# Two-layer transformer block with retention, windowed attention and routed experts

A Trainium2 kernel in raw Bass, and a series of changes to it. Each change is traced through the code, then its result is given.

Each of the two layers projects the normalised rows to queries, keys and values, scores the heads, mixes the result back into `h` and runs routed experts; layer 0 also has four retention items. For every head, PE writes scores to a PSUM bank, `head_max` on DVE moves them with the mask into a `prob` buffer, `exponentials` on ACT works in place, Pool multiplies by the reciprocal sum, `turn_p` on PE transposes, and `values` multiplies by `v_sb`. The `prob` buffers rotate over `PROBS` places inside `ring`, whose twelve units also hold input weights, `qT`, `kT`, output weights and expert weights at different times. Every engine has its own instruction stream, so the order between engines comes from counted semaphores such as `s_done`, `s_out`, `den_ready`, `p_ready` and `p_turned`. The sync queue loads a unit again only after waits that mark the end of its earlier use.

## The inputs

The reference program's inputs, by name, type and shape:

~~~text
x: float32 [1, 256, 1024]
mix_norm_even: float32 [1, 1024]
w_in_even: float32 [1, 1024, 3072]
w_out_even: float32 [1, 1024, 1024]
mix_norm_odd: float32 [1, 1024]
w_in_odd: float32 [1, 1024, 3072]
w_out_odd: float32 [1, 1024, 1024]
ffn_norm: float32 [2, 1024]
w_router_group: float32 [2, 1024, 4]
b_router_group: float32 [2, 4]
w_router_expert: float32 [2, 1024, 32]
b_router_expert: float32 [2, 32]
w_expert_gate: float32 [2, 32, 1024, 512]
w_expert_up: float32 [2, 32, 1024, 512]
w_expert_down: float32 [2, 32, 512, 1024]
final_norm: float32 [1024]
~~~

## The kernel

This version passes the check below. Parts that the changes do not touch are left out, as marked.

~~~python
from contextlib import ExitStack
import numpy as np
import concourse.bass as bass
from concourse import mybir
F32 = mybir.dt.float32
F32R = mybir.dt.float32r
I32 = mybir.dt.int32
U32 = mybir.dt.uint32
ALU = mybir.AluOpType
ACT = mybir.ActivationFunctionType
AX = mybir.AxisListType
P = 128
D = 1024
SEQ = 256
T = SEQ // P
C = D // P
LAYERS = 2
HEAD = 64
NW = 6
HEADS = (8, 16)
RET = 4
ROTATED = (3, 4)
BLOCKS = ((0, 1, 3, 5, 2, 4), (0, 1, 2, 3, 4, 5))
MIX_ORDER = ((0, 1, 4, 5, 6, 7, 2, 3), tuple(range(D // P)))
MIX_EARLY = {1: (0,), 2: (1,), 3: (2, 3)}
MIX_PART = (0, 1, 2, 3, 0, 1, 2, 0)
MIX_WAITS = {(0, 4): 1, (0, 5): 2, (0, 6): 3, (0, 7): 5, (1, 3): 4}
MIX_PARTS = 5
MIX_BEGUN, MIX_TAIL, MIX_LATE = 4, 2, 4
MIX_TURNS = ((0, 0), (0, 1), (0, 2), (0, 3), (0, 4), (0, 5), (0, 6), (1, 0), (0, 7), (1, 1), (1, 2), (1, 3),
             (1, 4), (1, 5), (1, 6), (1, 7))
MIX_TURN = {at: i for i, at in enumerate(MIX_TURNS)}
LOGITS_AT = 5
RG = 3
ROTATE_AT = (4, 6)
TURN_AT = (4, 6)
COPY_AT = (6, 8)
PARTS = 4
LAG = 4
PROBS = 6
EXPERTS = 32
GROUPS = 4
SLOTS = 32
GE = 4
GROUPS_OF = EXPERTS // GE
AHEAD = 2
HID = 512
UNITS = 12
PAIR_AT = (0, 2, 4, 6)
DOWN_AT = (8, 9, 10, 11)
KT_AT, QT_AT = 6, 7
HEADS_AT = 8
W_OUT_AT = (9, 10)
SPLIT_AT = 10
MIX_AT = 11
QUARTER = D // 4
MAX_ROUNDS = SEQ // SLOTS
EPS = 1e-6
FAR = 3.0e38
UNIT = 4096
CONST_WIDTHS = (
# ... lines 62 to 67 left out
KEPT_CONSTS = 3 * P + 40 + 3 * T * HEAD
HEAD_CONSTS = T * HEAD + 3 * P
CONST_AT = {}
# ... lines 71 to 74 left out
CONST_COLS = _at
def shape_constants():
    f = np.float32
    out = np.zeros((P, CONST_COLS), f)
    def put(name, a):
        at, w = CONST_AT[name]
        out[:, at:at + w] = np.asarray(a, f).reshape(P, w)
# ... lines 82 to 85 left out
    put("iota", np.tile(np.arange(33), (P, 1)))
    put("limits", np.tile(np.arange(1, MAX_ROUNDS) * SLOTS, (P, 1)))
# ... lines 88 to 90 left out
    def windows(dist):
        n = np.zeros(dist.shape)
        for window, dil in ((128, 1), (512, 4), (2048, 16)):
            n += (dist >= 0) & (dist % dil == 0) & (dist // dil <= window // dil)
        return n
# ... lines 96 to 119 left out
    def __init__(self, eng, sem, base=0):
        self.eng, self.sem, self.base, self.n = eng, sem, base, 0
    def link(self, ins):
        self.n += 1
        ins.then_inc(self.sem, 1)
        self.eng.wait_ge(self.sem, self.base + self.n)
def group_no(r, g):
    return r * GROUPS_OF + g
def expert_no(r, g, k):
    return r * EXPERTS + g * GE + k
GATE_STEPS = 4
SILU_LINKS = 3
def build(nc, x, mix_even, w_in_even, w_out_even, mix_odd, w_in_odd, w_out_odd, ffn_norm,
# ... lines 133 to 136 left out
    with ExitStack() as ctx:
        def sb(name, shape, dt=F32):
            return ctx.enter_context(nc.sbuf_tensor(name, shape, dt))
        def sem(name):
            return ctx.enter_context(nc.semaphore(name))
        def sems(name, n):
            return [sem(f"{name}{i}") for i in range(n)]
        def sb_at(name, shape, offset, dt):
            return nc.alloc_sbuf_tensor_at(name, shape, dt, offset=offset)
        def next_place():
            return -(-nc.sbuf_base // 32) * 32
        ring_at = next_place()
        ring = sb("ring", [P, UNITS, UNIT])
        h = sb("h", [P, T, D])
        xn_at = next_place()
# ... lines 152 to 162 left out
        psum = [ctx.enter_context(nc.psum_tensor(f"bank{i}", [P, 512], F32)) for i in range(8)]
        def const(name, *shape):
            at, w = CONST_AT[name]
            if name in ("ret_cos", "mask0"):
                v = ring[:, HEADS_AT, UNIT - HEAD_CONSTS + at - KEPT_CONSTS:UNIT - HEAD_CONSTS + at - KEPT_CONSTS + w]
            elif name == "mask1":
                v = ring[:, HEADS_AT, UNIT - w:UNIT]
            elif name == "decay":
                v = ring[:, MIX_AT, UNIT - w:UNIT]
            else:
                v = cst[:, at:at + w]
            if len(shape) == 2:
                v = v.rearrange("p (a b) -> p a b", a=shape[0])
            return v
# ... lines 177 to 187 left out
        mix_first = sb_at("mix_first", [P, C // 2, 512], xn_at, F32R)
        mix_last = sb_at("mix_last", [P, C // 2, 512], ring_at + 4 * W_OUT_AT[0] * UNIT, F32R)
        def mix_high(n, i):
            if n == 0 and MIX_PART[i] < 3:
                return mix_parts[:, MIX_PART[i], :]
            return mix_first[:, i, :] if i < C // 2 else mix_last[:, i - C // 2, :]
        h_low = sb_at("h_low", [P, C, SEQ], ring_at + 4 * MIX_AT * UNIT, F32R)
        h_high = sb_at("h_high", [P, C, SEQ], ring_at + 4 * (QT_AT * UNIT + 2048), F32R)
        split = sb_at("split", [P, PARTS, 2, 512], ring_at + 4 * SPLIT_AT * UNIT, F32R)
        w_high = [split[:, b, 0, :] for b in range(PARTS)]
        w_low = [split[:, b, 1, :] for b in range(PARTS)]
        qT = ring[:, QT_AT, 0:2048].rearrange("p (a s) -> p a s", a=8)
        kT = ring[:, KT_AT, 0:2048].rearrange("p (a s) -> p a s", a=8)
        probT = [xn[:, 384 * i:384 * i + 384] for i in range(4)]
        v_sb = ring[:, HEADS_AT, 0:2048].rearrange("p (t d) -> p t d", t=T)
        prob = [ring[:, HEADS_AT if i < 4 else KT_AT, 2048 + 384 * (i % 4):2048 + 384 * (i % 4) + 384]
                for i in range(PROBS)]
        rg = ring[:, KT_AT, 3072:4096].rearrange("p (t d) -> p t d", t=T)
        o_ret = ring[:, MIX_AT, 2048:3072].rearrange("p (t d) -> p t d", t=T)
        xT = scratch[:, 0:1024].rearrange("p (c s) -> p c s", c=C)
        hT = [xT, ring[:, W_OUT_AT[0], 2048:2048 + D].rearrange("p (c s) -> p c s", c=C)]
        onehot = scratch[:, 1024:1280].rearrange("p (t k s) -> p t k s", t=T, k=GE)
        eg = scratch[:, 1280:1408]
        gu = scratch[:, 1408:1664]
        hid = scratch[:, 1664:1792]
        h_flat = h[:, :, :].rearrange("p t d -> p (t d)")
        gated = [h_flat[:, 256 * i:256 + 256 * i].rearrange("p (t b s) -> p t b s", t=T, b=4) for i in range(GE)]
        gatedT = h_flat[:, 1024:1280]
        hidT = [h_flat[:, 1280 + 128 * i:1408 + 128 * i] for i in range(GE)]
        y_sb = h_flat[:, 1792:2048]
        acc = [psum[q][:, :].rearrange("p (t n) -> p t n", t=T) for q in range(4)]
        masked = scratch[:, 1280:1344].rearrange("p (t e) -> p t e", t=T)
        chosen = scratch[:, 1344:1472].rearrange("p (t c e) -> p t c e", t=T, c=2)
        lf = scratch[:, 1472:1536].rearrange("p (t e) -> p t e", t=T)
        gain_row = ring[:, 0, 0:D]
        sumsq, var, rstd, newt = (small[:, 2 * i:2 * i + 2] for i in range(4))
        den = small[:, 8:40].rearrange("p (h t) -> p h t", t=T)
# ... lines 225 to 333 left out
        dve_moe = sems("dve_moe", LAYERS)
        n_ret = [RET, 0]
        n_items = [n_ret[l] + HEADS[l] for l in range(LAYERS)]
        n_rot = [ROTATED[l] * T for l in range(LAYERS)]
        def turn_bank(ph, t, q):
            return psum[4 + 2 * t + q if ph % 2 == 0 else 2 * (1 - t) + q]
        def score_bank(l, m):
            return psum[m % 2 if l == 0 or m // 2 % 2 == 0 else 6 + m % 2]
        def mix_bank(n, t):
            return psum[t if n == 0 else 6 + t]
        block = ctx.enter_context(nc.Block())
        @block.sync
        def _(sp):
            gate_rows = w_gate.rearrange("l e (p c) n -> (l e) p (c n)", c=C)
            up_rows = w_up.rearrange("l e (p c) n -> (l e) p (c n)", c=C)
            down_rows = w_down.rearrange("l e (p j) n -> (l e) p (j n)", p=P)
            def load_pair(l, row, k):
                unit = PAIR_AT[k]
                sp.dma_start(ring[:, unit, :], gate_rows[row]).then_inc(pair_arrived[l][k], 16)
                sp.dma_start(ring[:, unit + 1, :], up_rows[row]).then_inc(pair_arrived[l][k], 16)
            def load_down(l, row, b):
                sp.dma_start(ring[:, DOWN_AT[b], :], down_rows[row]).then_inc(down_arrived[l][b], 16)
            def load_first(l):
                for k in range(GE - 1):
                    if k == 2:
                        sp.wait_ge(proj_done[l], T * NW)
                        load_w_out(l, 1)
                    else:
                        sp.wait_ge(proj_done[l], 2 * T * (k + 1))
                    load_pair(l, l * EXPERTS + k, k)
                sp.wait_ge(p_turned[l], HEADS[l])
                if l == 0:
                    sp.wait_ge(ret_normed, T)
                load_pair(l, l * EXPERTS + GE - 1, GE - 1)
                sp.wait_ge(pair_done[l], HEADS[l] // 2)
                load_down(l, l * EXPERTS, 0)
                sp.wait_ge(mixed, 2 * T * l + T * 2)
                for k in range(2, GE):
                    load_down(l, l * EXPERTS + k, k)
                sp.wait_ge(logits_done, T * (l + 1))
                load_down(l, l * EXPERTS + 1, 1)
            def next_pair(l, free, expert, k):
                sp.wait_ge(gate_up_done[l], free + 1)
                load_pair(l, l * EXPERTS + expert, k)
            def next_down(l, free, expert, b):
                sp.wait_ge(down_done[l], free + 1)
                load_down(l, l * EXPERTS + expert, b)
            def load_rest(l, r):
                def step(e, at, k):
                    next_down(l, e, at + GE, k)
                    next_pair(l, e + AHEAD, at + (GE + AHEAD), (k + AHEAD) % GE)
# ... lines 385 to 389 left out
            def load_across(l, r):
                for k in range(6):
                    e = r * EXPERTS + k - 6
                    next_down(l, e, EXPERTS - AHEAD + k if k < AHEAD else k - AHEAD, (k + AHEAD) % GE)
                    next_pair(l, e + AHEAD, k, k % GE)
            def load_w_out(l, n):
                sp.dma_start(ring[:, W_OUT_AT[n], :].rearrange("p (c n) -> p c n", c=C),
                             w_out[l][0].rearrange("(c p) n -> p c n", p=P)[:, :, 512 * n:512 * n + 512])\
                  .then_inc(w_arrived[6 + n], 16)
# ... lines 399 to 402 left out
            def load_gain(i, g):
                if i == 2:
                    sp.dma_start(gains[:, i, :], g.rearrange("(c p) -> p c", c=C),
                                 allow_slow_non_contiguous=True).then_inc(gain_loaded[i], 16)
                else:
                    sp.dma_start(gains[:, i, :], g.rearrange("(p c) -> p c", c=C)).then_inc(gain_loaded[i], 16)
            load_gain(0, mix[0][0])
            more = None
            for l in range(LAYERS):
                w_in_v = w_in[l][0].rearrange("(c p) n -> p c n" if l else "(p c) n -> p c n", c=C)
                for j in range(NW):
                    if l:
                        sp.wait_ge(gate_up_done[l - 1], expert_no(more, GROUPS_OF - 1, j // 2) + 1)
                    b = BLOCKS[l][j]
                    block, source = ring[:, j, :].rearrange("p (c n) -> p c n", c=C), w_in_v[:, :, 512 * b:512 * b + 512]
                    if j == 0:
                        for i, begun in enumerate(w_begun):
# ... lines 420 to 466 left out
        def _(pool):
            pool.memset(half_exp, -0.5).then_inc(pow_ready, 1)
            pool.wait_ge(pow_ready, 1)
            def rsqrt_norm(ph):
                for t in range(T):
                    pool.wait_ge(var_ready, T * ph + t + 1)
                    pool.tensor_tensor(rstd[:, t:t + 1], var[:, t:t + 1], half_exp[:, 0:1], ALU.pow).then_inc(pow_ready, 1)
            def gates(l):
                steps = 0
                def step(ins):
                    nonlocal steps
                    steps += 1
                    ins.then_inc(gate_steps, 1)
                    pool.wait_ge(gate_steps, GATE_STEPS * l + steps)
                e, by = gv[:, 4:6], gv[:, 8:10]
                weight = gv[:, 10:14].rearrange("p (t c) -> p t c", t=T)
                pool.wait_ge(first_gates, l + 1)
                step(pool.tensor_tensor(weight[:, :, 0], by, const("ones")[:, 0:T], ALU.mult))
                step(pool.tensor_tensor(weight[:, :, 1], by, e, ALU.mult))
                step(pool.tensor_tensor(gterm[:], chosen, weight.unsqueeze(3).broadcast_to([P, T, 2, EXPERTS]),
                                        ALU.mult))
                step(pool.tensor_tensor(gate[:, :, 0:EXPERTS], gterm[:, :, 0, :], gterm[:, :, 1, :], ALU.add))
                assert steps == GATE_STEPS
            for l in range(LAYERS):
                rsqrt_norm(2 * l)
                for m in range(HEADS[l]):
                    if l == 0 and m == 3:
                        pool.wait_ge(ret_var, 1)
                        pool.tensor_tensor(rrstd, rvar, half_exp[:, 0:1].broadcast_to([P, 8]),
                                           ALU.pow).then_inc(ret_pow, 1)
                    pool.wait_ge(den_ready[l], m + 1)
                    b = prob[(n_ret[l] + m) % PROBS].rearrange("p (b s) -> p b s", b=3)
                    pool.tensor_tensor(b, b, rden[:, m, :].unsqueeze(2).broadcast_to([P, 3, P]), ALU.mult)\
                        .then_inc(p_ready[l], 1)
                rsqrt_norm(2 * l + 1)
                gates(l)
            pool.wait_ge(var_ready, T * (2 * LAYERS + 1))
            pool.tensor_tensor(rstd, var, half_exp, ALU.pow).then_inc(pow_ready, T)
        @block.scalar
        def _(act):
            def square(ph, t, half):
                if ph % 2:
                    unused = mix_bank(1, t)[:, :] if half else ring[:, W_OUT_AT[0], 3072 + 512 * t:3584 + 512 * t]
                else:
                    unused = xn_t[:, t, 512 * half:512 * half + 512]
                act.activation(unused, h[:, t, 512 * half:512 * half + 512],
                               ACT.Square, accum_out=sq[:, t, half:half + 1]).then_inc(squared, 1)
            def copy_qkT(l, s):
                act.wait_ge(rot_turned[l], s + 1)
                j, t = divmod(s, T)
                src = psum[4 + s % 2][:, :].rearrange("p (a s) -> p a s", a=4)
                cols = slice(P * t, P * t + P)
                if l == 0:
                    q_pairs, k_pairs = (((0, 4), None), (None, (0, 4)), ((4, 2), (4, 2)))[j]
                else:
                    q_pairs, k_pairs = (((0, 4), None), ((4, 4), None), (None, (0, 4)), (None, (4, 4)))[j]
                if q_pairs:
                    a, n = q_pairs
                    last = act.copy(qT[:, a:a + n, cols], src[:, 0:n, :])
                if k_pairs:
                    a, n = k_pairs
                    last = act.copy(kT[:, a:a + n, cols], src[:, 4 - n:4, :])
                last.then_inc(qkT_ready[l], 1)
            def exponentials(l, m):
                act.wait_ge(s_out[l], m + 1)
                b = prob[(n_ret[l] + m) % PROBS]
                for t, cols in ((0, slice(0, P)), (1, slice(P, 3 * P))):
                    last = act.activation(b[:, cols], b[:, cols], ACT.Exp, bias=negm[:, m, t:t + 1], scale=-1.0,
                                          accum_out=den[:, m, t:t + 1])
                last.then_inc(exp_done[l], 1)
            def copy_pT(l, m):
                act.wait_ge(p_turned[l], m + 1)
                if m >= 4:
                    act.wait_ge(pair_done[l], (m - 4) // 2 + 1)
                act.copy(probT[m % 4], psum[2 + m % 2][:, 0:3 * P])\
                    .then_inc(pT_odd[l] if m % 2 else pT_even[l], 1)
            def copy_oT(l, a):
                act.wait_ge(pair_done[l], a + 1)
                act.copy(o_high[:, a, :], psum[4 + a % 2][:, 0:SEQ]).then_inc(oT_high, 1)
            def split_mix(l, n, i):
                c = MIX_ORDER[l][i]
                if i == 0:
                    act.wait_ge(w_arrived[6 + n], 16 * (l + 1))
                if (n, i) in MIX_WAITS:
                    act.wait_ge(mix_part_used, l * MIX_PARTS + MIX_WAITS[n, i])
                if n and i == 0:
                    act.wait_ge(pair_done[l], HEADS[l] // 2)
                if n and i == C // 2:
                    act.wait_ge(mixed, 2 * T * l + T)
                act.copy(mix_high(n, i), ring[:, W_OUT_AT[n], 512 * c:512 * c + 512]).then_inc(mix_high_ready, 1)
            def silu_inputs(l, e, first=False):
                act.wait_ge(gate_up_done[l], e + 1)
                if not first:
                    act.wait_ge(hid_ready[l], e)
                act.activation(eg, psum[6][:, 0:P], ACT.Exp, scale=-1.0)
                act.copy(gu, psum[6][:, 0:2 * P]).then_inc(gate_up_out[l], 1)
            def finish_expert(l, e):
                act.wait_ge(gated_turned[l], e + 1)
                act.copy(gatedT, psum[7][:, 0:SEQ]).then_inc(gatedT_ready[l], 1)
                act.wait_ge(down_done[l], e + 1)
                act.copy(y_sb, psum[4][:, 0:QUARTER]).then_inc(y_ready[l], 1)
            def group(l, r, g, last=False):
                for k in range(GE):
                    e = expert_no(r, g, k)
                    if last and l == LAYERS - 1 and k == 0:
                        act.wait_ge(gate_up_done[l], e + 1)
                        act.dma_start(gain_row, final_norm.partition_broadcast(P)).then_inc(fin_loaded, 16)
                    finish_expert(l, e)
                    if not last or k < GE - AHEAD:
                        silu_inputs(l, e + AHEAD)
            def split_hT(l, q):
                for t in range(T):
                    act.wait_ge(h_turned, 4 * (2 * l) + 2 * q + t + 1)
                    act.copy(h_high[:, 4 * q:4 * q + 4, P * t:P * t + P],
                             turn_bank(2 * l, t, q)[:, :].rearrange("p (a s) -> p a s", a=4)).then_inc(h_high_ready, 1)
            def split_chunks(l, j, first_c, last_c):
                for c in range(first_c, last_c):
                    u = C * j + c
                    if j == 0 and c in (0, 2):
                        act.wait_ge(w_begun[c // 2], 16 * (l + 1))
                    elif c in (0, C // 2):
                        act.wait_ge(w_arrived[j], 16 * (l + 1))
                    if u >= PARTS:
# ... lines 590 to 609 left out
            for l in range(LAYERS):
# ... lines 611 to 644 left out
                for i in range(HEADS[l] + LAG + 4):
# ... lines 646 to 651 left out
                    if l == 0 and i == HEADS[l] + 2:
                        for t in range(T):
                            act.wait_ge(ret_turned, t + 1)
                            act.copy(o_high[:, 4:8, P * t:P * t + P],
                                     psum[6 + t][:, :].rearrange("p (a s) -> p a s", a=4)).then_inc(retT_high, 1)
                    if 0 <= i - HEADS[l] - 3 < MIX_TAIL:
                        split_mix(l, *MIX_TURNS[MIX_BEGUN + i - HEADS[l] - 3])
                for at in MIX_TURNS[MIX_BEGUN + MIX_TAIL:]:
                    split_mix(l, *at)
                def turned_out(t, q):
                    act.wait_ge(h_turned, 4 * (2 * l + 1) + 2 * q + t + 1)
                    act.copy(hT[t][:, 4 * q:4 * q + 4, :],
                             turn_bank(2 * l + 1, t, q)[:, :].rearrange("p (a s) -> p a s", a=4)).then_inc(hT_copied, 1)
# ... lines 665 to 715 left out
        def _(pe):
            def keep_warm(n, data, bank=None):
                bank = psum[7] if bank is None else bank
                for _ in range(n):
                    pe.matmul(bank[:, :], data[:, 0:P], data, start=True, stop=True)
            def turn_part(ph, t, q):
                columns = (h_runs if ph else h_c)[:, t, :, :]
                for c in range(4):
                    last = pe.transpose(turn_bank(ph, t, q)[:, P * c:P * c + P], columns[:, 4 * q + c, :], ident)
                last.then_inc(h_turned, 1)
            def project(l, j, first_c, last_c):
                for c in range(first_c, last_c):
                    u = C * j + c
                    pe.wait_ge(w_low_ready, l * NW * C + u + 1)
                    for t in range(T):
                        s = T * j + t
                        if u in (0, 4):
                            pe.wait_ge(hT_ready, 4 * l + u // 2 + t + 1)
                        if c == 0 and j >= 2:
                            pe.wait_ge(bank_out[l][s % 4], s // 4)
                        high, low = h_high[:, c, P * t:P * t + P], h_low[:, c, P * t:P * t + P]
# ... lines 737 to 745 left out
            def turn_rot(l, s):
                pe.wait_ge(rot_ready[l], s + 1)
                if s >= 2:
                    pe.wait_ge(qkT_ready[l], s - 1)
                for a in range(4):
                    last = pe.transpose(psum[4 + s % 2][:, P * a:P * a + P], rot[s % 3][:, P * a:P * a + P], ident)
                last.then_inc(rot_turned[l], 1)
            def retention_scores(n):
# ... lines 754 to 758 left out
                pe.matmul(bank[:, 2 * P:3 * P], k[:, P:SEQ], q[:, P:SEQ], start=True, stop=True,
                          tile_position=(rows.start, 0)).then_inc(s_done[0], 1)
            def scores(l, m):
                if m >= 2:
                    pe.wait_ge(s_out[l], m - 1 if l == 0 else m - 2)
                elif l == 0:
                    pe.wait_ge(ret_ready, RET - 1 + m)
                heads = [(score_bank(l, n), slice(HEAD * (n % 2), HEAD * (n % 2) + HEAD))
                         for n in ((m,) if l == 0 else (m, m + 1))]
                q, k = qT[:, m // 2, :], kT[:, m // 2, :]
# ... lines 769 to 771 left out
                for bank, rows in heads:
                    pe.matmul(bank[:, P:3 * P], q[rows, P:SEQ], k[rows, :], start=True, stop=True,
                              tile_position=(rows.start, 0)).then_inc(s_done[l], 1)
            def item_scores(l, i):
                if i < n_ret[l]:
                    retention_scores(i)
                elif l == 0 or i % 2 == 0:
                    scores(l, i - n_ret[l])
            def retain(n):
                pe.wait_ge(ret_ready, n + 1)
                w = prob[n]
                for t, b, kt in ((0, 0, 0), (1, 1, 0), (1, 2, 1)):
                    last = pe.matmul(psum[6 + t][:, P * n:P * n + P], w[:, P * b:P * b + P],
                                     v_sb[:, kt, 512 + P * n:512 + P * n + P], start=(kt == 0), stop=(t == kt))
                last.then_inc(ret_done, 1)
            def turn_p(l, m):
                pe.wait_ge(p_ready[l], m + 1)
                if m >= 2:
                    pe.wait_ge(pT_odd[l] if m % 2 else pT_even[l], m // 2)
                b4 = prob[(n_ret[l] + m) % PROBS]
                for b in range(3):
                    last = pe.transpose(psum[2 + m % 2][:, P * b:P * b + P], b4[:, P * b:P * b + P], ident)
                last.then_inc(p_turned[l], 1)
            def values(l, a):
                pe.wait_ge(pT_even[l], a + 1)
                pe.wait_ge(pT_odd[l], a + 1)
                if a >= 2:
                    pe.wait_ge(oT_ready[l], a - 1)
                bank = psum[4 + a % 2]
                for kt in range(T):
                    for m in (2 * a, 2 * a + 1):
                        lo = HEAD * (m % 2)
                        cols = slice(P * kt, SEQ)
                        pT = probT[m % 4][:, 0:SEQ] if kt == 0 else probT[m % 4][:, SEQ:SEQ + P]
                        last = pe.matmul(bank[lo:lo + HEAD, cols], v_sb[:, kt, HEAD * m:HEAD * m + HEAD], pT,
                                         start=(kt == 0), stop=(kt == T - 1), tile_position=(0, lo))
                last.then_inc(pair_done[l], 1)
# ... lines 809 to 817 left out
            def gate_up(l, r, g, k, first=False):
                e = expert_no(r, g, k)
                if not first:
                    pe.wait_ge(gate_up_out[l], e)
                pe.wait_ge(pair_arrived[l][k], (group_no(r, g) + 1) * 32)
                if k == 0:
                    pe.wait_ge(xT_ready[l], group_no(r, g) * 2 + 1)
                for c in range(C):
                    if k == 0 and c == C // 2:
                        pe.wait_ge(xT_ready[l], group_no(r, g) * 2 + 2)
                    for j in range(4):
                        last = pe.matmul(
                            psum[6][32 * j:32 * j + 32, 0:2 * P].rearrange("p (a s) -> p a s", a=2),
                            xT[:, c, SLOTS * k:SLOTS * k + SLOTS],
                            ring[:, PAIR_AT[k]:PAIR_AT[k] + 2, 512 * c + P * j:512 * c + P * j + P],
                            start=(c == 0), stop=(c == C - 1), tile_position=(0, 32 * j))
                last.then_inc(gate_up_done[l], 1)
            def down(l, r, g, k):
# ... lines 836 to 843 left out
                for j in range(4):
                    for q in range(4):
                        last = pe.matmul(
                            psum[4][32 * q:32 * q + 32, 0:QUARTER], hidT[k][:, 32 * j:32 * j + 32],
                            ring[:, DOWN_AT[k], D * j + QUARTER * q:D * j + QUARTER * q + QUARTER],
                            start=(j == 0), stop=(j == 3), tile_position=(0, 32 * q))
                last.then_inc(down_done[l], 1)
# ... lines 851 to 859 left out
            def start_sums(q):
                last = pe.matmul(acc[q], ident, h[:, :, QUARTER * q:QUARTER * q + QUARTER], start=True, stop=False)
                if q == 3:
                    last.then_inc(sums_begun, 1)
# ... lines 864 to 904 left out
            def turn_retained():
                for t in range(T):
                    pe.wait_ge(ret_normed, t + 1)
                    for c in range(4):
                        last = pe.transpose(psum[6 + t][:, P * c:P * c + P], o_ret[:, t, P * c:P * c + P], ident)
                    last.then_inc(ret_turned, 1)
            def turn_mixed(l, t, q):
                pe.wait_ge(mix_added, 2 * T * l + T * q + t + 1)
                turn_part(2 * l + 1, t, q)
# ... lines 914 to 1018 left out
        def _(dve):
            norm_link = Chain(dve, dve_norm).link
            def variance(ph, t, squares):
                one = slice(t, t + 1)
                dve.wait_ge(squared, 4 * ph + squares)
                norm_link(dve.tensor_tensor(sumsq[:, one], sq[:, t, 0:1], sq[:, t, 1:2], ALU.add))
                dve.tensor_scalar(var[:, one], sumsq[:, one], 1.0 / D, EPS, ALU.mult, ALU.add).then_inc(var_ready, 1)
# ... lines 1026 to 1036 left out
            def scale_rows(l, t):
                dve.wait_ge(mix_xn_used, l + 1)
                dve.tensor_scalar(xn_c[:, t, :, :], h[:, t, :].rearrange("p (q c) -> p c q", c=C),
                                  rstd[:, t:t + 1], None, ALU.mult).then_inc(xn_ready, 1)
            def split_columns(l, q):
                for t in range(T):
                    dve.wait_ge(h_high_ready, 4 * l + 2 * q + t + 1)
                    part = (slice(None), slice(4 * q, 4 * q + 4), slice(P * t, P * t + P))
                    dve.tensor_tensor(h_low[part], turn_bank(2 * l, t, q)[:, :].rearrange("p (a s) -> p a s", a=4),
                                      h_high[part], ALU.subtract).then_inc(hT_ready, 1)
            def split_chunks(l, j, first_c, last_c):
                for c in range(first_c, last_c):
                    u = C * j + c
                    dve.wait_ge(w_high_ready, l * NW * C + u + 1)
                    dve.scalar_tensor_tensor(out=w_low[u % PARTS], in0=ring[:, j, 512 * c:512 * c + 512],
                                             scalar=gains[:, 2 * l, c:c + 1], in1=w_high[u % PARTS],
                                             op0=ALU.mult, op1=ALU.subtract).then_inc(w_low_ready, 1)
            def swish(t, half, link):
                dve.wait_ge(bank_out[0][(RG * T + t) % 4], RG * T // 4 + 1)
                e, gate_in = (v[:, t, 256 * half:256 * half + 256] for v in (rg, o_ret))
                link(dve.tensor_scalar(e, e, 1.0, None, ALU.add))
                link(dve.reciprocal(e, e))
                link(dve.tensor_tensor(e, e, gate_in, ALU.mult))
            def turned_out(l, t, q):
                dve.wait_ge(h_turned, 4 * (2 * l + 1) + 2 * q + t + 1)
                dve.tensor_copy(hT[t][:, 4 * q:4 * q + 4, :],
                                turn_bank(2 * l + 1, t, q)[:, :].rearrange("p (a s) -> p a s", a=4)).then_inc(hT_last, 1)
            def rotate(l, s, link):
                j, t = divmod(s, T)
                dve.wait_ge(proj_done[l], s + 1)
                if s >= 3:
                    dve.wait_ge(rot_turned[l], s - 2)
                kind = "ret" if l == 0 and j == 2 else "rope"
                if s == 0 and l == 0:
                    dve.wait_ge(const_loaded[1], 16)
                if kind == "ret":
                    dve.wait_ge(const_loaded[2], 3 * 16)
                form = "p (h d x) -> p h d x" if kind == "ret" else "p (h x d) -> p h x d"
                def halves(ap, n):
                    v = ap.rearrange(form, h=n, x=2)
                    return (v[:, :, :, 0], v[:, :, :, 1]) if kind == "ret" else (v[:, :, 0, :], v[:, :, 1, :])
# ... lines 1078 to 1081 left out
                dve.scalar_tensor_tensor(out=rot[s % 3].rearrange("p (h d) -> p h d", h=8),
                                         in0=bank.rearrange("p (h d) -> p h d", h=8), scalar=scale,
                                         in1=cos.unsqueeze(1).broadcast_to([P, 8, HEAD]), op0=ALU.mult, op1=ALU.mult)
                src, dst, sn = halves(bank, 8), halves(rot_tmp, 8), halves(sin, 1)
                for a in range(2):
                    last = dve.scalar_tensor_tensor(out=dst[a], in0=src[1 - a], scalar=scale,
                                                    in1=sn[a].broadcast_to([P, 8, HEAD // 2]),
                                                    op0=ALU.mult, op1=ALU.mult)
                last.then_inc(bank_out[l][s % 4], 1)
                dve.wait_ge(bank_out[l][s % 4], s // 4 + 1)
                dve.tensor_tensor(rot[s % 3], rot[s % 3], rot_tmp, ALU.add).then_inc(rot_ready[l], 1)
                dve.wait_ge(rot_ready[l], s + 1)
            def head_max(l, m):
                i = n_ret[l] + m
                dve.wait_ge(s_done[l], i + 1)
                if i >= PROBS + n_ret[l]:
                    dve.wait_ge(p_turned[l], m - PROBS + 1)
                elif i >= PROBS:
                    dve.wait_ge(ret_done, i - PROBS + 1)
                mask = const("mask0" if l == 0 else "mask1")
                for t, cols in ((0, slice(0, P)), (1, slice(P, 3 * P))):
                    last = dve.tensor_tensor_reduce(prob[i % PROBS][:, cols], score_bank(l, m)[:, cols], mask[:, cols],
                                                    -(HEAD ** -0.5), FAR, ALU.add, ALU.min, negm[:, m, t:t + 1])
                last.then_inc(s_out[l], 1)
            def copy_pT(l, m):
                dve.wait_ge(p_turned[l], m + 1)
                if m >= 4:
                    dve.wait_ge(pair_done[l], (m - 4) // 2 + 1)
                dve.tensor_copy(probT[m % 4], psum[2 + m % 2][:, 0:3 * P]).then_inc(pT_odd[l], 1)
            def head_sum(l, m, link):
                dve.wait_ge(exp_done[l], m + 1)
                dve.reciprocal(rden[:, m, 0:2], den[:, m, :])
                dve.reciprocal(rden[:, m, 2:3], den[:, m, 1:2]).then_inc(den_ready[l], 1)
            def decayed(n):
                dve.wait_ge(s_done[0], n + 1)
                dk = const("decay", RET, 2 * P)[:, n, :]
                dve.tensor_tensor(prob[n][:, 0:2 * P], psum[n % 2][:, 0:2 * P], dk, ALU.mult)
                dve.tensor_tensor(prob[n][:, 2 * P:3 * P], psum[n % 2][:, 2 * P:3 * P], dk[:, 0:P],
                                  ALU.mult).then_inc(ret_ready, 1)
            def retention_step(m, link):
                if m in (2, 3):
                    t = m - 2
                    if t == 0:
                        dve.wait_ge(ret_done, RET)
                    for n in range(RET):
                        last = dve.bn_stats(bnst[:, RET * t + n, :], psum[6 + t][:, P * n:P * n + P])
                    link(last)
                    for n in range(RET):
                        last = dve.bn_aggr(rstat[:, t, n, :], bnst[:, RET * t + n, :])
                    link(last)
                    if t:
                        dve.tensor_scalar(rvar.rearrange("p (t h) -> p t h", t=T), rstat[:, :, :, 1], EPS, None,
                                          ALU.add).then_inc(ret_var, 1)
                elif m == 5:
                    dve.wait_ge(ret_pow, 1)
                    step = small[:, 258:266]
                    link(dve.tensor_tensor(step, rrstd, rrstd, ALU.mult))
                    link(dve.tensor_tensor(step, step, rvar, ALU.mult))
                    link(dve.tensor_scalar(step, step, -0.5, 1.5, ALU.mult, ALU.add))
                    link(dve.tensor_tensor(rrstd, rrstd, step, ALU.mult))
                elif m in (6, 7):
                    t = m - 6
                    for n in range(RET):
                        at = RET * t + n
                        last = dve.tensor_scalar(o_ret[:, t, P * n:P * n + P], psum[6 + t][:, P * n:P * n + P],
                                                 rstat[:, t, n, 0:1], rrstd[:, at:at + 1], ALU.subtract, ALU.mult)
                    link(last)
                    dve.tensor_tensor(o_ret[:, t, :], o_ret[:, t, :], rg[:, t, :], ALU.mult).then_inc(ret_normed, 1)
            def route(l, t, link):
                dve.wait_ge(logits_done, T * l + t + 1)
                bank, bias = psum[4 + t], b_rt[:, l, :]
                for dst, cols in ((lg[:, t, 0:GROUPS], slice(0, GROUPS)), (lf[:, t, :], slice(GROUPS, 36))):
                    last = dve.scalar_tensor_tensor(out=dst, in0=bank[:, cols], scalar=rstd[:, t:t + 1],
                                                    in1=bias[:, cols], op0=ALU.mult, op1=ALU.add)
                link(last)
                link(dve.max(top[:, t, :], lg[:, t, :]))
# ... lines 1158 to 1200 left out
            def gate_slots(l, k, expert):
                dve.tensor_tensor(
                    gated[k][:], onehot[:, :, k, :].unsqueeze(2).broadcast_to([P, T, 4, SLOTS]),
                    gate[:, :, bass.ds(expert, 1)].unsqueeze(3).broadcast_to([P, T, 4, SLOTS]),
                    ALU.mult).then_inc(gated_ready[l], 1)
# ... lines 1206 to 1226 left out
            def group(l, r, g, after, between=None):
                for k in range(GE):
# ... lines 1229 to 1239 left out
                    if k < GE - AHEAD or after:
                        hidden(l, e + AHEAD, ahead)
                    if k == GE - AHEAD - 1 and after:
                        columns(l, group_no(*after))
            dve.memset(ring[:, HEADS_AT, 0:512], 0.0).then_inc(warm_ready, 1)
            norm_link(dve.memset(lg, -FAR))
            for l in range(LAYERS):
                def low_mix(n, i):
                    c = MIX_ORDER[l][i]
                    dve.wait_ge(mix_high_ready, len(MIX_TURNS) * l + MIX_TURN[n, i] + 1)
                    dve.tensor_tensor(mix_low[n][:, c, :], ring[:, W_OUT_AT[n], 512 * c:512 * c + 512], mix_high(n, i),
                                      ALU.subtract).then_inc(mix_low_ready, 1)
                def low_oT(a):
                    dve.wait_ge(oT_high, l * HEADS[0] // 2 + a + 1)
                    dve.tensor_tensor(o_low[:, (a + C // 2) % C, :], psum[4 + a % 2][:, 0:SEQ], o_high[:, a, :],
                                      ALU.subtract).then_inc(oT_ready[l], 1)
# ... lines 1256 to 1261 left out
                for j in range(NW + 1):
# ... lines 1263 to 1272 left out
                    if 0 < j <= ROTATED[l]:
                        rotate(l, T * (j - 1), link)
                    swishing = l == 0 and RG < j <= RG + T
                    if swishing:
                        swish(j - RG - 1, 0, link)
# ... lines 1278 to 1280 left out
                        rotate(l, T * (j - 1) + 1, link)
                    if swishing:
                        swish(j - RG - 1, 1, link)
                    if j < NW:
                        split_chunks(l, j, ROTATE_AT[1], C)
                if l == 0:
                    dve.wait_ge(router_loaded, 5 * LAYERS * 16)
                    for m in range(LAYERS):
                        last = dve.tensor_tensor(w_rt[:, m, :, :], w_rt[:, m, :, :],
                                                 gains_rt[:, m, :].unsqueeze(2).broadcast_to([P, C, GROUPS + EXPERTS]),
                                                 ALU.mult)
                    last.then_inc(w_rt_ready, 1)
                dve.wait_ge(const_loaded[2 + l], (3 if l == 0 else 1) * 16)
                for n in range(n_ret[l]):
                    decayed(n)
                low_pair = {2 * a + LAG + (5 if 2 * a + LAG + 5 <= HEADS[l] else 4): a for a in range(HEADS[l] // 2)}
                for m in range(HEADS[l] + LAG + 4):
                    if m < HEADS[l]:
                        head_max(l, m)
                    if 0 < m <= HEADS[l]:
                        head_sum(l, m - 1, link)
                    if l == 0 and m <= HEADS[l]:
                        retention_step(m, link)
                    if l and 0 <= m - LAG < HEADS[l] and (m - LAG) % 2:
                        copy_pT(l, m - LAG)
                    if m in low_pair:
                        low_oT(low_pair[m])
                    if l == 0 and m == HEADS[l] + 3:
                        dve.wait_ge(retT_high, T)
                        for t in range(T):
                            dve.tensor_tensor(o_low[:, 0:4, P * t:P * t + P],
                                              psum[6 + t][:, :].rearrange("p (a s) -> p a s", a=4),
                                              o_high[:, 4:8, P * t:P * t + P], ALU.subtract).then_inc(retT_ready, 1)
                    if 0 <= m - HEADS[l] - 4 < MIX_TAIL:
                        low_mix(*MIX_TURNS[MIX_BEGUN + m - HEADS[l] - 4])
                for at in MIX_TURNS[MIX_BEGUN + MIX_TAIL:-MIX_LATE]:
                    low_mix(*at)
                route_link = Chain(dve, dve_route[l]).link
                def add_mixed(n, t):
                    dve.wait_ge(mixed, 2 * T * l + 2 * n + t + 1)
                    hv = h[:, t, 512 * n:512 * n + 512]
                    dve.tensor_tensor(hv, hv, mix_bank(n, t)[:, :], ALU.add).then_inc(mix_added, 1)
                late = MIX_TURNS[-MIX_LATE:]
                for t in range(T):
                    add_mixed(0, t)
                    low_mix(*late[t])
# ... lines 1327 to 1350 left out
                        def next_round():
                            dve.tensor_scalar(posm[:, :, 0:EXPERTS], posm[:, :, 0:EXPERTS], -float(SLOTS), None,
                                              ALU.add).then_inc(round_begun[l], 1)
                            dve.wait_ge(round_begun[l], r + 1)
# ... lines 1355 to 1387 left out
_INS = ['x', 'mix_norm_even', 'w_in_even', 'w_out_even', 'mix_norm_odd', 'w_in_odd', 'w_out_odd', 'ffn_norm',
        'w_router_group', 'b_router_group', 'w_router_expert', 'b_router_expert', 'w_expert_gate',
        'w_expert_up', 'w_expert_down', 'final_norm']
def kernel(**inputs):
# ... lines 1392 to 1395 left out
    for name in _INS:
        a = np.ascontiguousarray(inputs[name])
        arrays[f"in_{name}"] = a
        args.append(nc.dram_tensor(f"in_{name}", a.shape, mybir.dt.from_np(a.dtype), kind="ExternalInput").ap())
    arrays["shape_consts"] = shape_constants()
    args.append(nc.dram_tensor("shape_consts", (P, CONST_COLS), F32, kind="ExternalInput").ap())
    args.append(nc.dram_tensor("out_0", (1, SEQ, D), F32, kind="ExternalOutput").ap())
# ... lines 1403 to 1406 left out
~~~

## The check

Each version is built for the chip and then run in the instruction-level simulator with its race detector on. The run must end, and the outputs must be finite and agree with the reference within bounds. A version can fail by a data race (a PSUM bank conflict among them), a semaphore race, a deadlock, NaN or inf, wrong values, a read of memory that it has not written, or a refusal by the build. The simulator fills memory that was never written with NaN and refuses most reads of bytes that still belong to an earlier tile.

## Change 1, to the kernel above

This one passes the check and is taken as given; a later change starts from it.

~~~diff
--- before.py
+++ after.py
@@ -36,8 +36,7 @@
 TURN_AT = (4, 6)
 COPY_AT = (6, 8)
 PARTS = 4
-LAG = 4
-PROBS = 6
+LAG = 3
 EXPERTS = 32
 GROUPS = 4
 SLOTS = 32
@@ -200,8 +199,7 @@
         kT = ring[:, KT_AT, 0:2048].rearrange("p (a s) -> p a s", a=8)
         probT = [xn[:, 384 * i:384 * i + 384] for i in range(4)]
         v_sb = ring[:, HEADS_AT, 0:2048].rearrange("p (t d) -> p t d", t=T)
-        prob = [ring[:, HEADS_AT if i < 4 else KT_AT, 2048 + 384 * (i % 4):2048 + 384 * (i % 4) + 384]
-                for i in range(PROBS)]
+        prob = [ring[:, HEADS_AT, 2048 + 384 * i:2048 + 384 * i + 384] for i in range(4)]
         rg = ring[:, KT_AT, 3072:4096].rearrange("p (t d) -> p t d", t=T)
         o_ret = ring[:, MIX_AT, 2048:3072].rearrange("p (t d) -> p t d", t=T)
         xT = scratch[:, 0:1024].rearrange("p (c s) -> p c s", c=C)
@@ -361,7 +359,7 @@
                     else:
                         sp.wait_ge(proj_done[l], 2 * T * (k + 1))
                     load_pair(l, l * EXPERTS + k, k)
-                sp.wait_ge(p_turned[l], HEADS[l])
+                sp.wait_ge(s_done[l], n_items[l])
                 if l == 0:
                     sp.wait_ge(ret_normed, T)
                 load_pair(l, l * EXPERTS + GE - 1, GE - 1)
@@ -495,7 +493,7 @@
                         pool.tensor_tensor(rrstd, rvar, half_exp[:, 0:1].broadcast_to([P, 8]),
                                            ALU.pow).then_inc(ret_pow, 1)
                     pool.wait_ge(den_ready[l], m + 1)
-                    b = prob[(n_ret[l] + m) % PROBS].rearrange("p (b s) -> p b s", b=3)
+                    b = prob[(n_ret[l] + m) % 4].rearrange("p (b s) -> p b s", b=3)
                     pool.tensor_tensor(b, b, rden[:, m, :].unsqueeze(2).broadcast_to([P, 3, P]), ALU.mult)\
                         .then_inc(p_ready[l], 1)
                 rsqrt_norm(2 * l + 1)
@@ -529,7 +527,7 @@
                 last.then_inc(qkT_ready[l], 1)
             def exponentials(l, m):
                 act.wait_ge(s_out[l], m + 1)
-                b = prob[(n_ret[l] + m) % PROBS]
+                b = prob[(n_ret[l] + m) % 4]
                 for t, cols in ((0, slice(0, P)), (1, slice(P, 3 * P))):
                     last = act.activation(b[:, cols], b[:, cols], ACT.Exp, bias=negm[:, m, t:t + 1], scale=-1.0,
                                           accum_out=den[:, m, t:t + 1])
@@ -788,7 +786,7 @@
                 pe.wait_ge(p_ready[l], m + 1)
                 if m >= 2:
                     pe.wait_ge(pT_odd[l] if m % 2 else pT_even[l], m // 2)
-                b4 = prob[(n_ret[l] + m) % PROBS]
+                b4 = prob[(n_ret[l] + m) % 4]
                 for b in range(3):
                     last = pe.transpose(psum[2 + m % 2][:, P * b:P * b + P], b4[:, P * b:P * b + P], ident)
                 last.then_inc(p_turned[l], 1)
@@ -1094,13 +1092,13 @@
             def head_max(l, m):
                 i = n_ret[l] + m
                 dve.wait_ge(s_done[l], i + 1)
-                if i >= PROBS + n_ret[l]:
-                    dve.wait_ge(p_turned[l], m - PROBS + 1)
-                elif i >= PROBS:
-                    dve.wait_ge(ret_done, i - PROBS + 1)
+                if m >= 4:
+                    dve.wait_ge(p_turned[l], m - 3)
+                elif l == 0:
+                    dve.wait_ge(ret_done, m + 1)
                 mask = const("mask0" if l == 0 else "mask1")
                 for t, cols in ((0, slice(0, P)), (1, slice(P, 3 * P))):
-                    last = dve.tensor_tensor_reduce(prob[i % PROBS][:, cols], score_bank(l, m)[:, cols], mask[:, cols],
+                    last = dve.tensor_tensor_reduce(prob[i % 4][:, cols], score_bank(l, m)[:, cols], mask[:, cols],
                                                     -(HEAD ** -0.5), FAR, ALU.add, ALU.min, negm[:, m, t:t + 1])
                 last.then_inc(s_out[l], 1)
             def copy_pT(l, m):
@@ -1293,7 +1291,7 @@
                 dve.wait_ge(const_loaded[2 + l], (3 if l == 0 else 1) * 16)
                 for n in range(n_ret[l]):
                     decayed(n)
-                low_pair = {2 * a + LAG + (5 if 2 * a + LAG + 5 <= HEADS[l] else 4): a for a in range(HEADS[l] // 2)}
+                low_pairs = 0
                 for m in range(HEADS[l] + LAG + 4):
                     if m < HEADS[l]:
                         head_max(l, m)
@@ -1303,11 +1301,13 @@
                         retention_step(m, link)
                     if l and 0 <= m - LAG < HEADS[l] and (m - LAG) % 2:
                         copy_pT(l, m - LAG)
-                    if m in low_pair:
-                        low_oT(low_pair[m])
+                    a, odd = divmod(m - LAG - (5 if m <= HEADS[l] else 4), 2)
+                    if a >= 0 and not odd and low_pairs <= a:
+                        low_oT(a)
+                        low_pairs = a + 1
                     if l == 0 and m == HEADS[l] + 3:
-                        dve.wait_ge(retT_high, T)
                         for t in range(T):
+                            dve.wait_ge(retT_high, t + 1)
                             dve.tensor_tensor(o_low[:, 0:4, P * t:P * t + P],
                                               psum[6 + t][:, :].rearrange("p (a s) -> p a s", a=4),
                                               o_high[:, 4:8, P * t:P * t + P], ALU.subtract).then_inc(retT_ready, 1)
~~~

## Change 2, to the kernel above

~~~diff
--- before.py
+++ after.py
@@ -529,7 +529,7 @@
                 last.then_inc(qkT_ready[l], 1)
             def exponentials(l, m):
                 act.wait_ge(s_out[l], m + 1)
-                b = prob[(n_ret[l] + m) % PROBS]
+                b = prob[(n_ret[l] + m) % 4]
                 for t, cols in ((0, slice(0, P)), (1, slice(P, 3 * P))):
                     last = act.activation(b[:, cols], b[:, cols], ACT.Exp, bias=negm[:, m, t:t + 1], scale=-1.0,
                                           accum_out=den[:, m, t:t + 1])
~~~

The change makes `exponentials` choose its `prob` buffer modulo 4 instead of modulo `PROBS`. Two things are to be checked: whether the buffer it picks for each head is the one `head_max` filled and the Pool multiply and `turn_p` later use, and whether the wait on `s_out[l]` orders its in-place writes against every other access to that buffer, `retain` included.

In layer 0 `n_ret` is 4 and `PROBS` is 6, so `head_max` fills `prob[4]`, `prob[5]`, `prob[0]`, `prob[1]`, `prob[2]` for heads 0 to 4, and the Pool multiply and `turn_p` follow the same sequence. The changed index sends `exponentials` to `prob[0]`, `prob[1]`, `prob[2]`, `prob[3]`, `prob[0]`. Head 0's exponentials therefore fall on item 0's decayed scores, which makes the values wrong too, but values are compared only after the run has ended.

`head_max(0, 0)` has i = 4 and waits for no `ret_done`; whether its `s_done[0]` at 5 covers `retain(0)`, the reader of `prob[0]`, depends on PE's order of calls, which is left out.

For head 4, Pool scales `prob[0]` on behalf of head 2 once `den_ready[0]` is 3, raised at DVE step 3. `exponentials(0, 4)` reads and rewrites `prob[0]` once `s_out[0]` is 5, raised at step 4. That `head_max` waits for `s_done[0]` at 9 and `ret_done` at 3, both raised by PE. The end of Pool's multiply is `p_ready[0]` at 3, which none of these waits names. Engines synchronise only through semaphores (the Trainium skill, architecture page), so ACT's read races Pool's write of `prob[0]`.

Verdict: it fails with a data race.

Result: the version failed with a data race.

~~~text
RaceCondition: Single-core race (core 0)
READ(ring) without proper synchronization with prior op WRITE(ring) which is Pool instruction #11, but this READ is only synchronized with Pool instructions through #8.
Prior Instruction I-737 :  PL TensorTensor wait:S[den_ready0]>=3 out=[dt.float32@ring_set+34816:[[49152, 128], [1, 384]]] in=[dt.float32@ring_set+34816:[[49152, 128], [1, 384]], dt.float32@small_set+46:[[320, 128], [1, 3], [0, 128]]] op=AluOpType.mult  update:S[p_ready0]++1
Current Instruction I-988 : ACT Activation wait:S[s_out0]>=5 out=[dt.float32@ring_set+34816:[[49152, 128], [1, 128]], dt.float32@small_set+16:[[320, 128], [1, 1]]] in=[dt.float32@ring_set+34816:[[49152, 128], [1, 128]], dt.float32@small_set+112:[[320, 128], [1, 1]], -1, 0] func=ActivationFunctionType.Exp 
~~~

## Change 3, to the kernel above

~~~diff
--- before.py
+++ after.py
@@ -788,7 +788,7 @@
                 pe.wait_ge(p_ready[l], m + 1)
                 if m >= 2:
                     pe.wait_ge(pT_odd[l] if m % 2 else pT_even[l], m // 2)
-                b4 = prob[(n_ret[l] + m) % PROBS]
+                b4 = prob[(n_ret[l] + m) % 4]
                 for b in range(3):
                     last = pe.transpose(psum[2 + m % 2][:, P * b:P * b + P], b4[:, P * b:P * b + P], ident)
                 last.then_inc(p_turned[l], 1)
~~~

The change makes `turn_p` choose the `prob` buffer it transposes modulo 4 instead of modulo `PROBS`. Two things are to be checked: whether the buffer read for head `m` is the one whose scaled probabilities `p_ready[l]` announces, and whether `p_turned[l]` marks the last read of the buffer that `head_max` overwrites after waiting on it.

Head m of layer 0 is item 4 + m, and `head_max`, `exponentials` and Pool use its index modulo `PROBS`: `prob[4]` for head 0, `prob[5]` for head 1, `prob[0]` for head 2. `turn_p(0, 0)` now reads `prob[0]`. Its one wait is `p_ready[0]` at 1, since the `pT_even` wait starts at m = 2. That count follows `den_ready[0]` at 1, raised at DVE step 1 after `exp_done[0]` at 1, so of ACT's exponentials it covers head 0 only.

At step 2 `head_max(0, 2)` fills `prob[0]` once `ret_done` is 1 and raises `s_out[0]` to 3; `exponentials(0, 2)` then rewrites `prob[0]` in place. `p_ready[0]` at 1 orders neither write against the transpose.

`head_max(0, 6)`, with i = 10, fills `prob[4]` after `p_turned[0]` at 1. The read which that count marks was of `prob[0]`, and `(n_ret[l] + m) % 4` never reaches 4 or 5. Head 0 would also get numbers that are not its own, but outputs are compared only after the run. The first transpose already races ACT's write of `prob[0]`.

Verdict: it fails with a data race.

Result: the version failed with a data race.

~~~text
RaceCondition: Single-core race (core 0)
READ(ring) without proper synchronization with prior op WRITE(ring) which is Activation instruction #81, but this READ is only synchronized with Activation instructions through #78.
Prior Instruction I-982 : ACT Activation wait:S[s_out0]>=3 out=[dt.float32@ring_set+34816:[[49152, 128], [1, 128]], dt.float32@small_set+12:[[320, 128], [1, 1]]] in=[dt.float32@ring_set+34816:[[49152, 128], [1, 128]], dt.float32@small_set+108:[[320, 128], [1, 1]], -1, 0] func=ActivationFunctionType.Exp 
Current Instruction I-2284 :  PE Matmult wait:S[p_ready0]>=1 out=[dt.float32@bank2_set:[[512, 128], [1, 128]]] in=[dt.float32@cst_set:[[808, 128], [1, 128]], dt.float32@ring_set+34816:[[49152, 128], [1, 128]]] start_tensor_calc=True stop_tensor_calc=True is_transpose=True tile_size=(128, 128) tile_position=(0, 0) 
~~~

## Change 4, on top of change 1

~~~diff
--- before.py
+++ after.py
@@ -359,7 +359,7 @@
                     else:
                         sp.wait_ge(proj_done[l], 2 * T * (k + 1))
                     load_pair(l, l * EXPERTS + k, k)
-                sp.wait_ge(s_done[l], n_items[l])
+                sp.wait_ge(p_turned[l], HEADS[l])
                 if l == 0:
                     sp.wait_ge(ret_normed, T)
                 load_pair(l, l * EXPERTS + GE - 1, GE - 1)
~~~

The change makes `load_first` wait on `p_turned[l]` at `HEADS[l]` instead of `s_done[l]` at `n_items[l]` before its last `load_pair`. Two things are to be checked: whether that count implies that every score matmul has finished reading `qT` and `kT` in the units being overwritten, and whether it can be reached without any engine needing a load that the sync queue issues after this wait.

`turn_p` of the last head waits for `p_ready[l]` at `HEADS[l]`. Pool raises that after `den_ready[l]`, `head_sum` raises `den_ready[l]` after `exp_done[l]`, and `exponentials` follows `s_out[l]`, each at the same count. The last `head_max` waits for `s_done[l]` at `n_ret[l] + HEADS[l]`, 12 or 16, which is `n_items[l]`. Matmuls complete in program order (the Trainium skill, TensorE), so every score read of `kT` in unit 6 and `qT` in unit 7 has ended. `proj_done[l]` at 12 and `ret_normed` at 2 cover `h_high` and `rg`.

Behind the wait `load_first` issues pair 3 and four `load_down` calls, expert weights for `gate_up` and `down`; `load_w_out(l, 1)` goes out earlier, at `k == 2`. The last `turn_p` also waits, in layer 1, for `pT_odd` at 7, behind which stand `pair_done` at 5, `oT_ready` at 3 and `oT_high` at 7; in layer 0, for `pT_odd` at 3, behind which stands `pair_done` at 1. Compute instructions raise all of these. The masks behind `const_loaded[2 + l]` were needed by the replaced count too: `scores(0, 7)` waits for `s_out[0]` at 6, `scores(1, 14)` for `s_out[1]` at 12.

Verdict: it passes the check.

Result: the version passed the check.
